# A change to a kernel

A Trainium2 kernel in raw Bass. Each change is traced through the code before it is run; then its result is given, and at the end why.

## The inputs

From the reference program:

~~~python
D_MODEL = 1024
BATCH = 1
SEQ = 256
DEPTH = 1
HEAD_DIM = 64
MIX_WIDTH = D_MODEL
FOX_WIDTH = MIX_WIDTH // 2
SB_WIDTH = MIX_WIDTH - FOX_WIDTH
N_FOX_HEADS = FOX_WIDTH // HEAD_DIM
N_SB_HEADS = SB_WIDTH // HEAD_DIM
IN_PROJ_WIDTH = 3 * FOX_WIDTH + 3 * SB_WIDTH + N_FOX_HEADS
Q_BLOCK = 128
N_MEM = 256
N_XATTN_HEADS = 4
XATTN_HEAD_DIM = D_MODEL // N_XATTN_HEADS
N_GROUPS = 4
EXPERTS_PER_GROUP = 4
N_EXPERTS = N_GROUPS * EXPERTS_PER_GROUP
TOP_K_IN_GROUP = 2
D_FF_EXPERT = D_MODEL // 4
EPS = 1e-6
DEPTH_2 = 2
GRID_W = 64
CTX_LEN = 256
F_GROUPS = 4
F_GROUP_DIM = D_MODEL // 16
F_WIDTH = F_GROUPS * F_GROUP_DIM
M_HEADS = 4
M_HEAD_DIM = 3 * D_MODEL // 32
M_WIDTH = M_HEADS * M_HEAD_DIM
M_CHUNK = 64
K_CONV = 5
A_HEADS = 4
A_NOPE = 64
A_ROPE = 32
A_V = 3 * D_MODEL // 32
A_WIDTH = A_HEADS * A_V
Q_LORA = D_MODEL // 4
KV_LORA = D_MODEL // 8
ROPE_THETA = 10000.0
MLP_HIDDEN = 4 * D_MODEL
MIX_WIDTH_2 = F_WIDTH + M_WIDTH + A_WIDTH
_drawn_inputs = setup_inputs
def setup_inputs(seed=0):
    out = dict(first_inputs(seed))
    for name, value in second_inputs(seed + 1).items():
        if name != "x":
            out[name + "_2"] = value
    return out
def setup_inputs(seed=0):
    import zlib
    import numpy as np
    out = dict(_drawn_inputs(seed))
    spreads = {}
    factors = {'norm_fox_out': 2.827,
     'norm_sb_out': 2.868,
     'norm_xattn': 8.0,
     'norm_mem': 8.0,
     'norm_ffn': 3.016,
     'b_router_group': 64.0,
     'b_router_expert': 6.702,
     'norm_final': 2.692,
     'g_norm1_2': 8.0,
     'g_norm2_2': 4.611,
     'g_mlstm_2': 27.814,
     'g_q_norm_2': 8.0,
     'g_kv_norm_2': 8.0}
    for name, (base, spread) in spreads.items():
        noise = np.random.default_rng([zlib.crc32(name.encode()), seed]).standard_normal(out[name].shape)
        drawn = base * np.exp(spread * noise) if base else spread * noise
        out[name] = __import__('jax').numpy.asarray(drawn.astype(out[name].dtype))
    for name, factor in factors.items():
        out[name] = (out[name] * factor).astype(out[name].dtype)
    return out
~~~

## The kernel

This version passes the check below. Parts that the changes do not touch are left out, as marked.

~~~python
from contextlib import ExitStack
import numpy as np
import concourse.bass as bass
from concourse import mybir
F32 = mybir.dt.float32
F32R = mybir.dt.float32r
ALU = mybir.AluOpType
ACT = mybir.ActivationFunctionType
AX_X = mybir.AxisListType.X
P = 128
D = 1024
KT = D // P
# ... lines 13 to 28 left out
AHEAD = 3
CTX, LAT, ALL = slice(0, T), slice(T, 2 * T), slice(0, 2 * T)
# ... lines 31 to 33 left out
LAYER_PIECES = 1 + N_IN2 + N_OUT2 + N_UPDN
# ... lines 35 to 43 left out
S_L = S_MOE + N_MOE
# ... lines 45 to 114 left out
N_CROWD = 3 * EG
GROUP_PIECES = 6 * EG
CROWD_AT = N_PIECES
def unit_pieces():
    order = [("gate", 0), ("up", 0)]
    for n in range(N_UNIT):
        if n + 1 < N_UNIT:
            order += [("gate", n + 1), ("up", n + 1)]
        order.append(("down", n))
    return order
MOE_ORDER = [(0, j) for j in range(GROUP_PIECES - 1)]
GU, DN = [], []
UNIT_DOWN = [S_MOE + 4 + 3 * a for a in range(N_UNIT - 1)]
for _e in range(N_CROWD + 1):
    if _e < N_CROWD:
        GU.append(S_MOE + len(MOE_ORDER))
        MOE_ORDER += [(1 + _e // EG, 6 * (_e % EG) + _j) for _j in range(4)]
    if _e == 0:
        UNIT_DOWN.append(S_MOE + len(MOE_ORDER))
        MOE_ORDER.append((0, GROUP_PIECES - 1))
    else:
        DN.append(S_MOE + len(MOE_ORDER))
        MOE_ORDER += [(1 + (_e - 1) // EG, 6 * ((_e - 1) % EG) + 4 + _j) for _j in range(2)]
assert len(MOE_ORDER) == N_MOE
N_MOD = 48
MOD_QK = 6
MOD_FOX = range(0, 8)
MOD_OUT, MOD_XQ, MOD_XO = 1, 3, 0
# ... lines 143 to 151 stand in the diff
        MOD_ORDER += [(1, 16 + 4 * _i + 2 * _j), (1, 17 + 4 * _i + 2 * _j), (0, MOD_LATE + 2 * _i + _j)]
MOD_ORDER += [(1, t) for t in range(8)] + [(1, t) for t in range(32, 48)] + [(1, t) for t in range(8, 16)]
UNITS = [("fox", h, None) for h in range(NF)] + [("xat", h, None) for h in range(NX)]
for _l in range(NL):
    if _l == 0:
        UNITS += [(f"mctx{_l}", h, None) for h in range(MH)]
    UNITS += [(f"mlat{_l}", h, q) for h in range(MH) for q in range(TB)]
UNIT0 = {}
for _i, _u in enumerate(UNITS):
    UNIT0.setdefault(_u[0], _i)
class Jobs:
    def __init__(self):
        self.first, self.engines, self.counted = {}, [], []
    def add(self, phase, count, engine, counted=True):
        self.first[phase] = len(self.engines)
        self.engines += [engine] * count
        self.counted += [counted] * count
    def number(self, phase, j=0):
        return self.first[phase] + j
    def full(self, n):
        return self.counted[: n + 1].count(True)
    def emptied(self, n):
        engine = self.engines[n]
        if engine.startswith("mlstm"):
            return "ml_sum", MH * (int(engine[-1]) + 1)
        return f"job_emptied_{engine}", self.engines[: n + 1].count(engine)
JOBS = Jobs()
for _phase, _count, _engine in [("qk", 8, "act"), ("v", 4, "act"), ("xkv", 8, "act"), ("out1", 4, "dve"),
# ... lines 180 to 191 left out
def build(nc, w_stream, mod_stream, c_rows, ml_dram, table_in, small_in, x_in, mem_in, ctx_in, out):
    with ExitStack() as stack:
        sems = {}
        def S(name):
            if name not in sems:
                sems[name] = stack.enter_context(nc.semaphore(name))
            return sems[name]
        base = (nc.sbuf_base + 31) // 32 * 32
        top = [0]
        def at(name, shape, off, dtype=F32):
            n = int(np.prod(shape[1:]))
            return nc.alloc_sbuf_tensor_at(name, list(shape), dtype, offset=base + 4 * off)
# ... lines 204 to 236 left out
        w0 = take(16464)
        assert base + 4 * top[0] <= nc.sbuf_top, (base + 4 * top[0], nc.sbuf_top)
# ... lines 239 to 274 left out
        mo = at("mo", [MD, MH, 512], w0 + 9808)
        va = at("va", [P, 4, 384], w0 + 11856)
        yfh = at("yfh", [P, 2, 512], w0 + 11856, F32R)
        pf = at("pf", [P, 2, 512], w0 + 13392)
        yf = pf
        yfl = at("yfl", [P, 2, 512], w0 + 13392, F32R)
        cq = at("cq", [P, 2, 512], w0 + 14416)
        ckv = at("ckv", [P, 512], w0 + 15440)
        kr = at("kr", [MD, 512], w0 + 15952)
        ya = at("ya", [MD, MH, 512], w0 + 14416)
        hh = at("hh", [P, MC, 512], w0, F32R)
        hl = at("hl", [P, MC, 512], w0 + 8192, F32R)
        rt = small[:, 96:224].rearrange("p (b c) -> p b c", b=TB)
        emax = small[:, 96:128].rearrange("p (d q h) -> p d q h", d=2, q=4)
        hden = small[:, 128:136].rearrange("p (d q) -> p d q", d=2)
        hvar = small[:, 136:140]
        hroot = small[:, 140:144]
        gsum, gcomb, eps2 = small[:, 232:240], small[:, 240:248], small[:, 248:249]
        prob = [sq[:, i, :] for i in range(2)]
        probT = [sq[:, 2 + i, :] for i in range(2)]
        fa = sq[:, 0:2, :].rearrange("p a (b c) -> p a b c", b=TB)
        rows = [rows_buf[32 * d:32 * d + MH] for d in range(2)]
        pair = [stack.enter_context(nc.psum_tensor(f"pair{i}", [P, 1024], F32)) for i in range(4)]
        bank = [pair[i // 2][:, 512 * (i % 2):512 * (i % 2) + 512] for i in range(8)]
        uh_f32 = at("uh_f32", [P, KT, 2 * T], uh_at)
        late_slot = [at("mod_w0", [P, 1024], lw_at), at("mod_w1", [P, 1024], sq_at + 2048)]
        late_c = at("mod_c", [P, 2, 1024], rows_at + 512)
        mod_w = [[uh_f32[:, 4 * k:4 * k + 4, CTX] for k in range(2)], [late_slot[k][:, :] for k in range(2)]]
        mod_c = [[uv[:, 4 * k:4 * k + 4, CTX] for k in range(2)], [late_c[:, k, :] for k in range(2)]]
# ... lines 304 to 312 stand in the diff
                return qk_w[g % 2], qk_c
            return (fox_w[g % 2], fox_c) if g < MOD_QK + len(MOD_FOX) else (mod_w[0][g % 2], mod_c[0])
        def tab(name, rows=P):
            a, n = COL[name]
            return table[0:rows, a:a + n]
        def ltab(name):
            a, n = LCOL[name]
            return lw[:, a:a + n]
        ident, ones = tab("ident"), tab("ones")
        row_ident = [ident[32 * d:32 * d + MH, 32 * d:32 * d + MH] for d in range(2)]
        m_ge = tab("m_ge").rearrange("p (k t) -> p k t", k=2)
        rt_bank = bank[JOBS.number("moe_y", 3) % 4]
        gate_banks = [bank[6], bank[JOBS.number("moe_y", 2) % 4]]
        turn_banks = [bank[JOBS.number("moe_y", 0) % 4], bank[JOBS.number("moe_y", 1) % 4], bank[6], bank[7]]
        rt_count, rt_rank, rt_root = rt_bank[:, 336:340], rt_bank[:, 340:348], rt_bank[:, 348:350]
        slot_of, slot_sums = bank[7][:, 0:T], bank[7][:, T:T + 24]
        slots = route[:, 64:82].rearrange("p (g c) -> p g c", g=3)
        tok_v = route[:, 48:60].rearrange("p (b c) -> p b c", b=TB)
        dest = route[:, 44:46].rearrange("p (b c) -> p b c", b=TB)
        lead_w = route[:, 32:40].rearrange("p (b c) -> p b c", b=TB)
        def tok_major(x, b, f):
            c = T + f % 2 * P
            return x[:, 4 * b + f // 2, c:c + P]
        def tok_chunk(x, c):
            return x[:, 2 * c:2 * c + 2, LAT]
        def crowd(g):
            return slice((g - 1) * P, g * P)
        TRI = [(0, 0), (1, 1), (0, 1)]
        def tri(c):
# ... lines 342 to 351 left out
        class Chain:
# ... lines 353 to 360 left out
            def end(self, turns):
                assert self.n - self.start == self.per, (self.n - self.start, self.per)
# ... lines 363 to 376 left out
        def ml_pair(l, h):
            return pair[mlb(l, 2 * (h % 2)) // 2][:, :].rearrange("p (d t) -> p d t", d=2)
# ... lines 379 to 438 left out
        def _(pool):
# ... lines 440 to 444 left out
            def load_c(dst):
                for k in range(2):
                    src = c_all[:, k * 1024:(k + 1) * 1024].to_broadcast([P, 1024])
                    if len(dst[k].shape) == 3:
                        src = src.rearrange("p (a b) -> p a b", a=4)
                    pool.dma_start(dst[k], src).then_inc(S("mod_c_in"), 16)
            def load_w(dst, g, first):
                if g >= first + 2:
                    pool.wait_ge(S("mod_used"), g - 1)
                src = mod_stream[g]
                if len(dst.shape) == 3:
                    src = src.rearrange("p (a b) -> p a b", a=4)
                pool.dma_start(dst, src).then_inc(S(f"mod_in{g % 2}"), 16)
            load_c(qk_c)
            for g in range(MOD_QK):
                load_w(qk_w[g % 2], g, 0)
            pool.wait_ge(S("u_v"), normed("mem")[1])
            pool.dma_start(res[:, :, CTX], ctx_in).then_inc(S("ctx_in"), 16)
            pool.wait_ge(S("job_full"), JOBS.full(JOBS.number("v", 3)))
            load_c(fox_c)
            for g in range(MOD_QK, MOD_QK + len(MOD_FOX)):
                load_w(fox_w[g % 2], g, 0)
            pool.wait_ge(S("job_full"), JOBS.full(JOBS.number("xkv", 7)))
            load_c(mod_c[0])
            for g in range(MOD_QK + len(MOD_FOX), MOD_IN):
                load_w(mod_w[0][g % 2], g, 0)
            pool.wait_ge(S("crowd_y_lo"), 3)
            load_w(in_w[1], MOD_IN + 1, MOD_IN)
# ... lines 473 to 482 stand in the diff
                    pool.wait_ge(S("ml_e"), 8)
                cols = lin_cols(l)
                pool.dma_start(rb(l, h, k, cols), ml_dram[l, :, h, cols].rearrange("(o d) t -> o d t", o=1)
                               .to_broadcast([P, 2, cols.stop - cols.start])).then_inc(S(f"rb_in{h}_{k}"), 16)
            for l in range(NL):
                cols = lin_cols(l)
                for d in range(2):
                    pool.wait_ge(S("ml_rows"), 2 * l + d + 1)
                    pool.dma_start(ml_dram[l, d], rows[d][:, 3, :]).then_inc(S("rows_out"), 16)
                pool.wait_ge(S("rows_out"), 32 * (l + 1))
                pool.wait_ge(S("gcol_full"), 2 * l + 2)
                for k in range(2):
                    row_load(l, 2, k)
                pool.wait_ge(S("job_full"), JOBS.full(JOBS.number(f"va_{l}", 3)))
                row_load(l, 0, 0)
                if l:
                    row_load(l, 3, 0)
                pool.wait_ge(S("sm_s"), UNIT0["mlat1"] if l == 0 else len(UNITS))
                pool.wait_ge(S("conv_done"), 8 * l + 8)
                for h, k in ((0, 1), (1, 0), (1, 1)):
                    row_load(l, h, k)
                if l:
                    row_load(l, 3, 1)
                else:
                    for k in range(2):
                        row_load(l, 3, k)
                for j in range(2):
                    pool.wait_ge(S("u_l"), U_AT[f"y_{l}"] + MH + j + 1)
                    for q in range(4):
                        for dst, src in ((uh, yfh), (ul, yfl)):
                            pool.tensor_copy(dst[MD:P, 4 * j + q, cols],
                                             src[32 * q:32 * q + 32, j, cols]).then_inc(S("y_moved"), 1)
# ... lines 515 to 522 stand in the diff
        def _(act):
            ch = Chain(act, "act_step")
            hi_at = [0]
            hi_end = [S_MOE]
            def hi_part(s, landed, used):
                act.wait_ge(S(f"piece_in{s}"), landed)
                if used is not None:
                    act.wait_ge(S("piece_used"), used)
                act.activation(wh[:, s, :], ring[:, s, :], ACT.Copy).then_inc(S("w_hi"), 1)
            def split(to):
                while hi_at[0] <= min(to, hi_end[0] - 1):
                    n = hi_at[0]
                    hi_part(n % RING, 16 * (n // RING + 1), n - 3 if n >= RING else None)
                    hi_at[0] += 1
            def split_turn(i, per, base, lo, hi):
                for j in range(lo, hi + 1):
                    n = base + j
                    hi_part(n % RING, i * (4 * per) + 16 * (n // RING + 1), i * per + (n - 3))
            def square(name, t, src, p, n, after=True):
                if t == 0 and name not in LOOPED:
                    dst = sq[0:p, 3, 0:n]
                else:
                    dst = sq[0:p, t % 2, 0:n]
                    if t >= 3:
                        act.wait_ge(S("norm_add"), ADD_AT[name] + t - 2)
                if len(src.shape) == 3:
                    dst = dst.rearrange("p (a t) -> p a t", a=src.shape[1])
                act.activation(dst, src, ACT.Square).then_inc(S("norm_sq"), 1)
            def root(name, p, n, width, dst=None, eps=None):
# ... lines 552 to 624 left out
            for i in range(NF + 1):
                if i < NF:
# ... lines 627 to 629 left out
                    if i == 0:
                        act.wait_ge(S("mod_used"), MOD_QK)
# ... lines 632 to 721 left out
            def crowd_out(g):
                act.wait_ge(S("crowd_y"), g)
                act.activation(xgh[:, :, crowd(g)], pair[3][:, :].rearrange("p (f t) -> p f t", f=KT),
# ... lines 725 to 775 left out
            for l in range(NL):
                cols = lin_cols(l)
                n = cols.stop - cols.start
                p0 = S_L + l * LAYER_PIECES + 1
                if l:
                    root(f"n1_{l}", P, 2 * T, D)
                round_mod(l, 0)
                for j in range(8):
                    split(p0 + j + AHEAD)
                    if l == 0 and j == 1:
                        for t in range(4):
                            square("fin1", t, res[:, 2 * t:2 * t + 2, LAT], P, 512)
                    if l == 0 and j == 5:
                        root("fin1", P, T, D, sq[:, 2, 0:T])
                    if j in (2, 3):
                        log1p_rows(rows[j - 2][:, 1, :], rows[j - 2][:, 2, :], "ml_f", 2 * l + j - 1, "ml_ln")
                    b = full(act, f"mqk_{l}", j)
                    if j == 7:
                        act.activation(kr[64:64 + RD, :], b[MD:MD + RD, :], ACT.Copy)
                    if j < 4 and l:
                        last = act.activation(qkp[:, j, 1, 2:258], b[0:MD, 0:T], ACT.Copy)
                    else:
                        last = act.activation(qkp[:, j, :, 2:258],
                                              b[0:MD, :].rearrange("p (s t) -> p s t", s=2), ACT.Copy)
                    emptied(last, "act")
                split(p0 + 11 + AHEAD)
                for j in range(4):
                    b = full(act, f"mv_{l}", j)
                    emptied(act.activation(mv[:, j, :, 0:MD], b[:, 0:384].rearrange("p (h d) -> p h d", h=MH), ACT.Copy),
                            "act")
# ... lines 806 to 821 stand in the diff
                    emptied(act.activation(cq[:, j, cols], b[:, 0:n], ACT.Copy), "act")
                split(p0 + 18 + AHEAD)
                b = full(act, f"ckv_{l}", 0)
                emptied(act.activation(ckv[:, :], b[:, :], ACT.Copy), "act")
                wait_emptied(act, f"ckv_{l}", 0)
                if l == 0:
                    for j in range(2):
                        square("cq_0", j, cq[:, j, :], P, 512)
                else:
                    square("cq_1", 0, cq[:, :, LAT], P, 512)
# ... lines 832 to 837 stand in the diff
                    act.activation(emax[:, d, :, :], bank[4 + d][:, 16:32].rearrange("p (a b) -> p a b", a=4),
                                   ACT.Exp, scale=-1.0)
                    act.activation(gcol[:, d, :, :], bank[4 + d][:, 0:16].rearrange("p (a b) -> p a b", a=4),
                                   ACT.Copy).then_inc(S("gcol_in"), 1)
                def spectrum(s, phase):
                    sc = slice(cols.start + s * T, cols.start + (s + 1) * T)
                    for ft in range(2):
                        b = full(act, f"{phase}{s}_{l}", ft)
                        if phase == "fa":
                            last = act.activation(fa[:, ft, :, :], b[:, :].rearrange("p (a t) -> p a t", a=2), ACT.Copy)
                        else:
                            last = act.activation(yf[:, ft, sc], b[:, 0:T], ACT.Copy)
                        emptied(last, "act")
                root(f"cq_{l}", P, n, 256)
                square(f"ckv_{l}", 0, ckv[:, :], P, 512)
                spectrum(0, "fa")
                if l:
                    root(f"ckv_{l}", P, 512, 128)
                spectrum(0, "fy")
                if l == 0:
                    root(f"ckv_{l}", P, 512, 128)
                    spectrum(1, "fa")
                    spectrum(1, "fy")
                for h in range(MH):
                    b = full(act, f"uq_{l}", h)
                    emptied(act.activation(qa[:, h, cols], b[0:MD, 0:n], ACT.Copy, scale=MD ** -0.5), "act")
                for h in range(MH):
                    b = full(act, f"kn_{l}", h)
                    emptied(act.activation(ka[0:64, h, :], b[0:64, :], ACT.Copy), "act")
# ... lines 867 to 930 left out
                for m in range(KT + lag):
                    if m < KT:
                        split(p0 + N_IN2 + min(m, KT - 2) + AHEAD)
# ... lines 934 to 936 left out
                split(p0 + N_IN2 + KT - 1 + AHEAD)
                root(f"n2_{l}", P, n, D)
                round_mod(l, 1)
                for half, name in enumerate("ab"):
                    pu = p0 + N_IN2 + N_OUT2 + half * 32
                    b0, f0 = JOBS.number(f"up{name}_{l}"), JOBS.full(JOBS.number(f"up{name}_{l}"))
                    h0 = (2 * l + half) * MC
# ... lines 944 to 960 left out
                    if half == 0:
# ... lines 962 to 986 left out
        def _(pe):
# ... lines 988 to 1392 left out
            for l in range(NL):
                cols = lin_cols(l)
                n = cols.stop - cols.start
                p0 = S_L + l * LAYER_PIECES + 1
# ... lines 1397 to 1405 left out
                if l == 0:
                    outs = [(lambda: bank[4], P, "ml_g_full"), (lambda: claim("mqk_0", 0)[0:MD, :], MD, "job_full"),
                            (lambda: claim("mqk_0", 1)[0:MD, :], MD, "job_full")]
                    parts(p0 - 1)
                    pe.wait_ge(S("w_lo"), p0 + 2)
                    def half(ready, cc, j, k):
                        o, m, _ = outs[j]
                        pe.wait_ge(S("u_l"), U_AT[ready] + k + 1)
                        return prod(o[:, cc], p0 - 1 + j, k, uh[:, k, cc], ul[:, k, cc], k == 0, k == KT - 1, m=m,
                                    skip_group_check=True)
                    for j in range(3):
                        outs[j] = (outs[j][0](),) + outs[j][1:]
                        for k in range(3):
                            half("c1_0", CTX, j, k)
                    for k in range(3, KT):
                        if k == 5:
                            norm("n1_0", P, T)
                        for j in range(3):
                            half("c1_0", CTX, j, k)
                    for k in range(KT):
                        for j in range(3):
                            if k == KT - 1 and j:
                                begun.append(p0 - 1 + j)
                            last = half("n1_0", LAT, j, k)
                            if k == KT - 1:
                                last.then_inc(S(outs[j][2]), 1)
                else:
                    b = [claim(f"mqk_{l}", j) for j in range(2)]
                    together(f"n1_{l}", p0 - 1, [(bank[4][:, :], P, ALL, True, "ml_g_full"),
                                                 (b[0][0:MD, 0:n], MD, cols, True, "job_full"),
                                                 (b[1][0:MD, 0:n], MD, cols, True, "job_full")])
                for j in range(2, 8):
                    if l == 0 and j == 4:
                        norm("fin1", P, T)
                    tiles_of(f"mqk_{l}", j, p0 + j, MD if j < 7 else P, cols if j < 4 else ALL)
                banks = [claim(f"mv_{l}", j) for j in range(4)]
                for s in range(4):
                    parts(p0 + 8 + s)
                    for tb in range(4):
                        for k in range(2):
                            t = slice(tb * P, (tb + 1) * P)
                            last = prod_t(banks[tb][:, 0:384], p0 + 8 + s, k * 384, 384, uh[:, 2 * s + k, t],
                                          ul[:, 2 * s + k, t], s + k == 0, s == 3 and k == 1)
                        if s == 3:
                            finish(last)
                for j in range(4):
                    tiles_of(f"mo_{l}", j, p0 + 12 + j, MD, cols)
                for j in range(2):
                    tiles_of(f"cq_{l}", j, p0 + 16 + j, P, cols)
                tiles_of(f"ckv_{l}", 0, p0 + 18, P, ALL)
                for j in range(2):
                    tiles_of(f"pf_{l}", j, p0 + 19 + j, P, cols)
                for d in range(2):
                    pe.wait_ge(S("ml_rows"), 2 * l + d + 1)
                    for kb in range(4):
                        for k, r in enumerate((0, 4)):
                            last = mm(bank[4 + d][:, 16 * k + kb * MH:16 * k + (kb + 1) * MH],
                                      rows[d][:, r, kb * P:(kb + 1) * P], row_ident[d], start=True, stop=True)
                    last.then_inc(S("gcol_full"), 1)
                cn = tab("cn").rearrange("p (b n) -> p b n", b=2)
                sn = tab("sn").rearrange("p (b n) -> p b n", b=2)
                def spectrum(s, phase):
                    c0 = cols.start + s * T
                    for ft in range(2):
                        b = claim(f"{phase}{s}_{l}", ft)
                        wait_emptied(pe, f"pf_{l}" if phase == "fa" else f"fa{s}_{l}", ft)
                        for nb in range(TB):
                            if phase == "fa":
                                last = mm(b[:, nb * T:(nb + 1) * T], pf[:, ft, c0 + nb * P:c0 + (nb + 1) * P],
                                          tab("cdsd"), start=True, stop=True)
                            else:
# ... lines 1477 to 1482 stand in the diff
                    spectrum(0, "fy")
                pe.wait_ge(S("norm_rstd"), NORM[f"cq_{l}"] + 1)
                norm(f"ckv_{l}", P, 512)
                if l == 0:
                    spectrum(1, "fa")
                    spectrum(1, "fy")
                else:
                    spectrum(0, "fy")
                pe.wait_ge(S("norm_out"), normed(f"cq_{l}")[1])
                pe.wait_ge(S(f"lw_in{l}"), 16)
                uq = ltab("uq").rearrange("p (k c) -> p k c", k=2)
                for h in range(MH):
                    b = claim(f"uq_{l}", h)
                    for k in range(2):
                        last = mm(b[0:MD, 0:n], uq[:, k, h * MD:(h + 1) * MD], cq[:, k, cols],
                                  start=(k == 0), stop=(k == 1))
                    finish(last)
                for h in range(MH + 1):
                    b = claim(f"rot_{l}", h)
                    if h < MH:
                        wait_emptied(pe, f"uq_{l}", h)
                    src = qa[:, h, LAT] if h < MH else kr[:, LAT]
                    finish(mm(b[0:MD, 0:T], tab("rot", MD), src, start=True, stop=True))
                pe.wait_ge(S("norm_out"), normed(f"ckv_{l}")[1])
                ukv = ltab("ukv")
                for h in range(MH):
                    b = claim(f"kn_{l}", h)
                    finish(mm(b[0:64, :], ukv[:, h * 64:(h + 1) * 64], ckv[:, :], start=True, stop=True))
# ... lines 1511 to 1563 left out
                s = p0 + N_IN2
# ... lines 1565 to 1590 left out
                for half, name in enumerate("ab"):
                    pu = p0 + N_IN2 + N_OUT2 + half * 32
                    b0 = JOBS.number(f"up{name}_{l}")
                    e_dve, e_act = JOBS.emptied(b0 - 1)[1], JOBS.emptied(b0)[1]
                    if half == 0:
# ... lines 1596 to 1602 left out
                    with pe.Fori(1 if half == 0 else 0, MC // 4) as i:
# ... lines 1604 to 1614 left out
                    ready = 2 + MC * (2 * l + half)
# ... lines 1616 to 1630 left out
        def _(dve):
# ... lines 1632 to 1638 left out
            def split(to):
                while lo_at[0] <= min(to, lo_end[0] - 1):
                    lo_part(lo_at[0] % RING, lo_at[0] + 1)
                    lo_at[0] += 1
# ... lines 1643 to 1728 left out
            def dot(l, k, which, out, spent_to):
                dve.tensor_tensor_reduce(out=spent_to, in0=mod_w[l][k], in1=mod_c[l][which], scale=1.0, scalar=0.0,
                                         op0=ALU.mult, op1=ALU.add, accum_out=out)
            def mod_last(l, k, which, out):
                return dve.tensor_tensor_reduce(out=mod_w[l][k], in0=mod_w[l][k], in1=mod_c[l][which], scale=1.0,
                                                scalar=0.0, op0=ALU.mult, op1=ALU.add, accum_out=out)
            def mod_tiles(n, spent_to):
                for _ in range(n):
                    g = mod_at[0]
                    k = g % 2
                    dve.wait_ge(S(f"mod_in{k}"), 16 * (g // 2 + 1))
                    if g:
                        dve.wait_ge(S("mod_used"), g)
                    if g in MOD_STAGES:
                        dve.wait_ge(S("mod_c_in"), 32 * (MOD_STAGES.index(g) + 1))
                    w, c = mod_buffers(g)
                    for which in (1, 0):
                        last = dve.tensor_tensor_reduce(out=w if which == 0 else spent_to, in0=w, in1=c[which], scale=1.0,
                                                        scalar=0.0, op0=ALU.mult, op1=ALU.add,
                                                        accum_out=modv[:, 2 * g + which:2 * g + which + 1])
                    last.then_inc(S("mod_used"), 1)
                    mod_at[0] += 1
            for s in range(8):
# ... lines 1752 to 1756 left out
                if s >= 5:
                    mod_tiles(1, spent[:, :, :])
# ... lines 1759 to 1761 left out
            for s in range(MOD_QK - 3):
                mod_tiles(1, spent[:, :, :])
# ... lines 1764 to 1779 left out
            for i in range(NF + 2):
# ... lines 1781 to 1784 left out
                if i in MOD_FOX:
                    mod_tiles(1, spent[:, :, :])
# ... lines 1787 to 1824 left out
            def add_to_res(phase, name, first, mods, gain, hi, lo, v):
                for s in range(4):
                    split(first + 2 * s + AHEAD)
                    if s < mods:
                        mod_tiles(1, spent[:, :, :])
# ... lines 1830 to 1844 left out
            for s in range(4):
                split(S_XQ + 2 * s + AHEAD)
                if s < MOD_XQ:
                    mod_tiles(1, spent[:, :, :])
# ... lines 1849 to 1960 left out
            dve.wait_ge(S("mod_used"), MOD_MOE)
# ... lines 1962 to 1966 left out
            dve.memset(modv[:, 2 * N_MOD:4 * N_MOD], 0.0).then_inc(S("macc_out"), 1)
# ... lines 1968 to 1983 left out
            for a in range(N_UNIT):
# ... lines 1985 to 1994 left out
                mod_tiles(MOD_UNIT[a], spent[:, :, :])
# ... lines 1996 to 2007 left out
            def crowd_out(g):
                dve.wait_ge(S("crowd_y_hi"), g)
                tt(xgl[:, :, crowd(g)], pair[3][:, :].rearrange("p (f t) -> p f t", f=KT), xgh[:, :, crowd(g)].bitcast(F32),
# ... lines 2011 to 2028 left out
            dve.wait_ge(S("mod_used"), MOD_IN)
# ... lines 2030 to 2058 left out
            def mod_bias(l, first=0, last=N_MOD, gains=range(2)):
                m = slice(2 * (N_MOD * l + first), 2 * (N_MOD * l + last))
                ch.link(tt(modv[:, m], modv[:, m], tab("b_mod")[:, m], ALU.add))
                for k2 in gains:
                    c = 2 * (l * 48 + 8 + 24 * k2)
                    ch.link(stt(gmod[:, 2 * l + k2, :], modv[:, c:c + 16], 1.0, tab(f"g{k2 + 1}_{l}"),
                                ALU.add, ALU.mult))
# ... lines 2066 to 2084 left out
            for l in range(NL):
                cols = lin_cols(l)
                n = cols.stop - cols.start
                p0 = S_L + l * LAYER_PIECES + 1
                norm_mod(l, 0)
                split(p0 + 3)
# ... lines 2091 to 2112 left out
                                                           data1=rr[:, src, r], initial=init, op0=op,
                                                           op1=ALU.bypass))
                    scan(2, 1, ALU.add)
                    ch.link(tt(rr[:, 0, :], rr[:, 0, :], rr[:, 2, :], ALU.subtract))
                    scan(3, 0, ALU.max)
                    ch.link(tt(rr[:, 4, :], rr[:, 2, :], rr[:, 3, :], ALU.add))
                    ts(rr[:, 3, :], rr[:, 3, :], -1.0, None, ALU.mult).then_inc(S("ml_rows"), 1)
                taps = tab(f"conv_{l}", MD).rearrange("p (h t) -> p h t", h=8)
                def conv(j):
                    wait_emptied(dve, f"mqk_{l}", j)
                    segs = slice(0, 2) if (l == 0 or j >= 4) else slice(1, 2)
                    cc = cols if j < 4 else ALL
                    o = qc[:, j, cc].rearrange("p (s t) -> p s t", t=T)
                    ch.link(ts(o, qkp[:, j, segs, 0:T], taps[:, j, 0:1], None, ALU.mult))
                    for t in range(1, 5):
                        last = stt(o, qkp[:, j, segs, t:t + T], taps[:, j, t:t + 1], o, ALU.mult, ALU.add)
                        if t < 4:
                            ch.link(last)
                    last.then_inc(S("conv_sum"), 1)
                for j in range(16):
                    split(p0 + j + AHEAD)
                    if j < 2:
                        gate_bias(j)
                    if 2 <= j < 10:
                        conv(j - 2)
                    if j in (11, 13):
                        gate_rows((j - 11) // 2)
                    if l == 0 and j == 1:
                        add_squares("fin1", 512)
# ... lines 2142 to 2153 stand in the diff
                split(p0 + 20 + AHEAD)
                g = tab(f"g_qn_{l}")
                dve.wait_ge(S("norm_rstd"), NORM[f"cq_{l}"] + 1)
                for j in range(2):
                    last = stt(cq[:, j, cols], cq[:, j, cols], g[:, j:j + 1], rstd[:, 0:n], ALU.mult, ALU.mult)
                last.then_inc(S("norm_out"), 1)
                dve.wait_ge(S("norm_rstd"), NORM[f"ckv_{l}"] + 1)
                stt(ckv[:, :], ckv[:, :], tab(f"g_kvn_{l}"), rstd[:, :], ALU.mult, ALU.mult).then_inc(S("norm_out"), 1)
                for h in range(MH + 1):
                    b = full(dve, f"rot_{l}", h)
                    o = qa[:, h, LAT] if h < MH else kr[:, LAT]
                    t1 = sq[0:MD, 2 + h // 2, (h % 2) * T:(h % 2 + 1) * T]
                    tt(t1, b[0:MD, 0:T], tab("sin", MD), ALU.mult)
                    ch.link(tt(o, o, tab("cos", MD), ALU.mult))
                    emptied(tt(o, o, t1, ALU.add), "dve")
                dve.wait_ge(S("job_emptied_dve"), JOBS.emptied(JOBS.number(f"rot_{l}", MH))[1])
                for h in range(MH):
                    last = dve.tensor_copy(ka[64:96, h, :], kr[64:96, :])
                last.then_inc(S("mla_keys"), 1)
                units = range(UNIT0["mctx0"], UNIT0["mlat1"]) if l == 0 else range(UNIT0["mlat1"], len(UNITS))
                for i in range(units.start, units.stop + 2):
                    if i < units.stop:
                        neg_max(i)
                        divide(i)
                    if i >= units.start + 2:
                        out_of(i - 2)
                dve.wait_ge(S("sm_out"), units.stop)
                def rest_y(i):
# ... lines 2182 to 2228 left out
                    stt(mo[:, h, cols], bank[6 + h % 2][0:MD, cols], gm[:, h:h + 1], mo[:, h, cols], ALU.mult,
                        ALU.mult).then_inc(S("u_v"), 1)
                def head_rest(h):
                    rest(f"y_{l}", MH + 2 + h,
                         [(ul[0:MD, MH + h, cols], mo[:, h, cols], uh[0:MD, MH + h, cols], None)])
                args(0, 0)
                for t, (h, kb) in enumerate(ML_STEPS):
                    if t + 1 < len(ML_STEPS):
                        args(*ML_STEPS[t + 1])
                    weigh(h, kb)
                    if h == 0 and kb < 3:
                        rest_y(2 * kb)
                        rest_y(2 * kb + 1)
                    if kb == 0 and h:
                        head_quot(h - 1)
                    if kb == 1 and h >= 2:
                        head_rest(h - 2)
                    if kb == 3 and h:
                        head_value(h - 1)
                head_quot(MH - 1)
                head_rest(MH - 2)
                head_value(MH - 1)
                head_rest(MH - 1)
                def gated(l, m, b, chunk):
                    for which, cc in ((1, CTX), (0, LAT)):
                        if l and which:
                            continue
                        c = 2 * (l * 48 + 8 * chunk + m) + which
# ... lines 2257 to 2273 stand in the diff
                    for j in range(2):
                        dve.memset(small[:, 94 + j:95 + j], 0.0).then_inc(S("hid_lo"), 1)
                for half, name in enumerate("ab"):
                    pu = p0 + N_IN2 + N_OUT2 + half * 32
                    h0 = (2 * l + half) * MC
                    split(pu + AHEAD - 1)
                    g0 = N_MOD + 24 * half
                    kept = 1 + 8 * half
                    def late_one(i, j):
                        if half == 0:
# ... lines 2284 to 2291 stand in the diff
                        mod_last(1, t % 2, 0, macc[:, j:j + 1]).then_inc(S("mod_used"), 1)
                        if half == 0 and j % 2:
                            late_gate(i, j // 2)
                    def late_gate(i, j):
                        t = 3 * j + 2
                        g = MOD_LATE + t
                        dve.wait_ge(S(f"mod_in{t % 2}"), i * 48 + 16 * (g // 2 + 1))
                        dve.wait_ge(S("mod_used"), i * 6 + g)
                        dot(1, t % 2, 1, macc[:, 2 * j + 5:2 * j + 6], pair[2][:, :])
                        mod_last(1, t % 2, 0, macc[:, 2 * j + 4:2 * j + 5]).then_inc(S("mod_used"), 1)
                    def late_one_keep(i):
                        if half == 0:
                            dve.wait_ge(S("mod_used"), i * 6 + (MOD_LATE + 6))
                            dve.tensor_copy(modv[:, bass.ds(i * 4 + 2 * MOD_LATE, 4)], macc[:, 4:8])
                        else:
                            dve.wait_ge(S("mod_used"), i * 4 + (g0 + 4))
                        dve.tensor_copy(modv[:, bass.ds(i * 8 + (2 * N_MOD + 32 + 32 * half), 8)]
                                        .rearrange("p (a b) -> p a b", b=2)[:, :, 0:1],
                                        macc[:, 0:4].rearrange("p (a b) -> p a b", b=1)).then_inc(S("macc_out"), 1)
                    def late_two(i, j):
                        g = g0 + 16 + j
                        dve.wait_ge(S(f"mod_in{j}"), i * 16 + 16 * (g // 2 + 1))
                        dve.wait_ge(S("mod_used"), i * 2 + g)
                        if j == 0:
                            dve.wait_ge(S("macc_out"), i + (kept + 4))
                        dot(1, j, 1, macc[:, 2 * j + 1:2 * j + 2], pair[2][:, :])
                        mod_last(1, j, 0, macc[:, 2 * j:2 * j + 1]).then_inc(S("mod_used"), 1)
                    def late_two_keep(i):
                        dve.wait_ge(S("mod_used"), i * 2 + (g0 + 18))
                        dve.tensor_copy(modv[:, bass.ds(i * 4 + (2 * N_MOD + 16 * half), 4)],
# ... lines 2322 to 2334 left out
                    if l == 0 and half == 0:
                        dve.wait_ge(S("macc_out"), 1 + 4)
                        mod_bias(0, MOD_LATE, N_MOD, ())
                    lo_at[0] = pu + MC + AHEAD
                    pd = pu + MC
                    nxt = ("n1_1" if l == 0 else "fin2") if half else None
                    b0, f0 = JOBS.number(f"dn{name}_{l}"), JOBS.full(JOBS.number(f"dn{name}_{l}"))
                    if nxt:
                        dve.wait_ge(S("hid_lo"), 2 + MC * (2 * l + half + 1))
# ... lines 2344 to 2379 left out
                    elif nxt:
# ... lines 2381 to 2386 left out
                        mod_bias(1)
# ... lines 2388 to 2402 left out
def pack(inputs):
# ... lines 2404 to 2435 left out
    for l in range(NL):
# ... lines 2437 to 2450 left out
        for half in range(2):
            slots += fm(f["w_up_2"][l], half * FF // 2, (half + 1) * FF // 2) + list(wd[half])
    assert len(slots) == N_PIECES
    for e in range(NE):
        both = np.concatenate([f["w_exp_gate"][0, e], f["w_exp_up"][0, e]], 1).reshape(4, 2, P, 512)
        slots += list(both.transpose(0, 2, 1, 3).reshape(4, P, PIECE)) + downs[e]
    stream = np.stack(slots)
    assert stream.shape == (N_PIECES + N_MOE, P, PIECE), stream.shape
# ... lines 2459 to 2484 left out
    for axis in range(2):
        pos = (t // 64 if axis == 0 else t % 64).astype(np.float32)
        for half in range(2):
            for i in range(nf):
                r = axis * 16 + half * 8 + i
                ang[r] = pos * freqs[i]
                other = axis * 16 + (1 - half) * 8 + i
                rot[64 + other, 64 + r] = -1.0 if half == 0 else 1.0
# ... lines 2493 to 2522 left out
        for i, row in enumerate((0, 64, 32, 96)):
# ... lines 2524 to 2545 left out
~~~

## The check

Each version is built for the chip and then run in the instruction-level simulator with its race detector on. The run must end, and the outputs must be finite and agree with the reference within bounds. A version can fail by a data race, a semaphore race, a deadlock, NaN or inf, wrong values, a read of memory that it has not written, or a refusal by the build. The simulator fills memory that was never written with NaN and refuses most reads of bytes that still belong to an earlier tile.

## Change 1, to the kernel above

~~~diff
--- before.py
+++ after.py
@@ -143,9 +143,10 @@
 MOD_MOE = MOD_QK + len(MOD_FOX) + MOD_OUT + MOD_XQ + MOD_XO
 MOD_UNIT = (0, 1, 1, 1, 1, 1, 1, 0)
 MOD_IN = MOD_MOE + sum(MOD_UNIT)
-MOD_LATE = MOD_IN + 16
-MOD_STAGES = (0, MOD_QK, MOD_QK + len(MOD_FOX), MOD_IN, MOD_LATE)
-assert MOD_STAGES[3:] == (24, 40)
+MOD_OUT2 = MOD_IN + 10
+MOD_LATE = MOD_OUT2 + 6
+MOD_STAGES = (0, MOD_QK, MOD_QK + len(MOD_FOX), MOD_IN, MOD_OUT2)
+assert (MOD_IN, MOD_LATE) == (24, 40)
 MOD_ORDER = [(0, t) for t in range(MOD_LATE)]
 for _i in range(4):
     for _j in range(2):
@@ -304,9 +305,11 @@
         fox_w = [uh_f32[:, 4 * k:4 * k + 4, LAT] for k in range(2)]
         fox_c = [uv[:, 4 * k:4 * k + 4, LAT] for k in range(2)]
         in_c = at("in_c", [P, 2, 1024], w0 + 11856)
-        in_w = [at("in_w0", [P, 1024], w0 + 13904)[:, :], late_slot[0][:, :]]
-        in_spent = at("in_spent", [P, 1024], w0 + 10832)
+        in_w = [at("in_w0", [P, 1024], w0)[:, :], late_slot[0][:, :]]
+        out_spent = at("out_spent", [P, 1024], w0 + 4160)
         def mod_buffers(g):
+            if g >= MOD_OUT2:
+                return mod_w[1][g % 2], mod_c[1]
             if g >= MOD_IN:
                 return in_w[g % 2], [in_c[:, k, :] for k in range(2)]
             if g < MOD_QK:
@@ -473,10 +476,11 @@
             sem, count = JOBS.emptied(JOBS.number("moe_y", 3))
             pool.wait_ge(S(sem), count)
             load_c([in_c[:, k, :] for k in range(2)])
+            pool.wait_ge(S("conv_sum"), 2)
             load_w(in_w[0], MOD_IN, MOD_IN)
-            for g in range(MOD_IN + 2, MOD_LATE):
+            for g in range(MOD_IN + 2, MOD_OUT2):
                 load_w(in_w[g % 2], g, MOD_IN)
-            pool.wait_ge(S("mod_used"), MOD_LATE)
+            pool.wait_ge(S("mod_used"), MOD_OUT2)
             pool.dma_start(lw[:, :], small_in[0]).then_inc(S("lw_in0"), 16)
             def row_load(l, h, k):
                 if l == 0 and h == 3:
@@ -515,8 +519,8 @@
                 if l + 1 < NL:
                     pool.wait_ge(S("job_full"), JOBS.full(JOBS.number(f"out_{l}", 0)))
                     load_c(mod_c[l + 1])
-                    for g in range(MOD_LATE, 2 * N_MOD):
-                        load_w(mod_w[l + 1][g % 2], g, MOD_LATE)
+                    for g in range(MOD_OUT2, 2 * N_MOD):
+                        load_w(mod_w[l + 1][g % 2], g, MOD_OUT2)
                     pool.wait_ge(S("mod_used"), (l + 2) * N_MOD)
                     pool.dma_start(lw[:, :], small_in[l + 1]).then_inc(S(f"lw_in{l + 1}"), 16)
         @block.scalar
@@ -806,16 +810,12 @@
                 for j in range(4):
                     split(p0 + 12 + j + AHEAD)
                     b = full(act, f"mo_{l}", j)
-                    if l == 0 and j == 2:
-                        act.wait_ge(S("mod_used"), MOD_IN + 11)
                     emptied(act.activation(mo[:, j, cols], b[0:MD, 0:n], ACT.Sigmoid), "act")
                 for j in range(8):
                     cc = cols if j < 4 else ALL
                     act.wait_ge(S("conv_sum"), 8 * l + j + 1)
                     act.activation(qc[:, j, cc], qc[:, j, cc], ACT.Silu).then_inc(S("conv_done"), 1)
                 act.preload_act_table_set("natural_log_exp_and_others")
-                if l == 0:
-                    act.wait_ge(S("mod_used"), MOD_LATE)
                 for j in range(2):
                     split(p0 + 16 + j + AHEAD)
                     b = full(act, f"cq_{l}", j)
@@ -832,6 +832,8 @@
                 for j in range(2):
                     split(p0 + 19 + j + AHEAD)
                     b = full(act, f"pf_{l}", j)
+                    if l == 0 and j == 0:
+                        act.wait_ge(S("mod_used"), MOD_OUT2)
                     emptied(act.activation(pf[:, j, cols], b[:, 0:n], ACT.Copy), "act")
                 for d in range(2):
                     act.wait_ge(S("gcol_full"), 2 * l + d + 1)
@@ -1477,6 +1479,8 @@
                                 mm(b[:, 0:T], fa[:, ft, nb, 0:P], cn[:, nb, :], start=(nb == 0), stop=False)
                                 last = mm(b[:, 0:T], fa[:, ft, nb, P:2 * P], sn[:, nb, :], start=False, stop=(nb == 1))
                         finish(last)
+                if l == 0:
+                    pe.wait_ge(S("mod_used"), MOD_OUT2)
                 norm(f"cq_{l}", P, n)
                 spectrum(0, "fa")
                 if l == 0:
@@ -2142,12 +2146,18 @@
                     if l == 0 and j == 10:
                         mod_bias(0, 16, MOD_IN, ())
                         dve.wait_ge(S("norm_rstd"), NORM["fin1"] + 1)
-                    if l == 0:
-                        mod_tiles(1, in_spent[:, :] if j < 11 else pair[3][:, :])
+                    if l == 0 and j >= 9:
+                        mod_tiles(1, pair[3][:, :])
                     if l == 0 and 10 <= j < 14:
                         for k in (2 * j - 20, 2 * j - 19):
                             stt(res[:, k, LAT], res[:, k, LAT], tab("g_fin1")[:, k:k + 1], sq[:, 2, 0:T], ALU.mult,
                                 ALU.mult).then_inc(S("fin1_tile"), 1)
+                split(p0 + 16 + AHEAD)
+                if l == 0:
+                    mod_tiles(1, pair[3][:, :])
+                split(p0 + 17 + AHEAD)
+                if l == 0:
+                    mod_tiles(2, pair[3][:, :])
                 split(p0 + 18 + AHEAD)
                 if l == 0:
                     add_squares("cq_0", 512)
@@ -2257,17 +2267,19 @@
                         src = b[:, cc] if l == 0 else b[:, 0:T]
                         last = stt(res[:, m, cc], src, modv[:, c:c + 1], res[:, m, cc], ALU.mult, ALU.add)
                     return last
-                if l == 0:
-                    dve.wait_ge(S("mod_used"), MOD_LATE)
-                    mod_bias(0, MOD_IN, MOD_LATE, (1,))
                 for m in range(KT):
                     split(p0 + N_IN2 + min(m, KT - 2) + AHEAD)
                     b = full(dve, f"out_{l}", m)
                     emptied(gated(l, m, b, 2), "dve")
+                    if l == 0 and m >= 2:
+                        mod_tiles(1, out_spent[:, :])
                     if m >= 2 + l:
                         add_square(f"n2_{l}", m - 1 - l, P, n)
                 for m in range(KT - 1 - l, KT):
                     add_square(f"n2_{l}", m, P, n)
+                if l == 0:
+                    dve.wait_ge(S("mod_used"), MOD_LATE)
+                    mod_bias(0, MOD_IN, MOD_LATE, (1,))
                 split(p0 + N_IN2 + KT - 1 + AHEAD)
                 norm_mod(l, 1)
                 if l == 0:
@@ -2284,8 +2296,6 @@
                             t, turn, g = j + j // 2, 6, MOD_LATE + j + j // 2
                         else:
                             t, turn, g = j, 4, g0 + j
-                        if half == 0 and j == 0:
-                            dve.wait_ge(S("mod_c_in"), 32 * len(MOD_STAGES))
                         dve.wait_ge(S(f"mod_in{t % 2}"), i * (8 * turn) + 16 * (g // 2 + 1))
                         if j == 0:
                             dve.wait_ge(S("macc_out"), i + kept)
~~~

### Trace

1. Hunks in order.
 - Constants: `MOD_OUT2` = 34, `MOD_LATE` = 40, stage list (0, 6, 14, 24, 34).
 - Buffers: `in_w[0]` moves to w0..w0+1024, `in_spent` goes, `out_spent` is w0+4160..5184. Tiles from 34 use `mod_w[1]`, `mod_c[1]`.
 - Pool: waits `conv_sum` 2 before loading tile 24, loads 26..33, waits `mod_used` 34, loads `lw`. Tiles 34 and up load after job `out_0` 0.
 - ACT: two `mod_used` waits removed, one (34) added before `pf`.
 - PE: `mod_used` 34 before `norm("cq_0")`.
 - DVE: tiles at j 9..15 and after two new splits, all into `pair[3]`. Tiles in the out loop at m 2..7 into `out_spent`. `mod_bias` moves after that loop. A `mod_c_in` wait is removed from `late_one`.

2. Tile count. j = 9..15 gives 7 (24..30), then 1 (31), then 2 (32, 33): the last is 33 = `MOD_OUT2` - 1. m = 2..7 gives 34..39, so `MOD_LATE` = 40 is reached. `mod_buffers` switches at exactly 34. `MOD_MOE` + sum(`MOD_UNIT`) is 18 + 6 = 24, as the assert says.

3. Load semaphores. Tile 24 waits `mod_in0` >= 16*13; its even predecessors 0..22 are 12 loads. Tile 26 loads after `mod_used` 25. Tiles 34 and 35 skip the `load_w` wait, but Pool already passed `mod_used` 34. Tile 36 waits 35, tile 39 waits 38, tile 40 waits 39. Only one load per parity is unconsumed, so two DMAs never mix counts on one semaphore. `mod_c_in` at tile 34 needs 32*5 = 160: five `load_c` calls of two DMAs each. The wait removed from `late_one` asked for the same 160, which DVE has by then.

4. Does the new `in_w[0]` hit live data? The declarations of `qkp` and its neighbours are left out. By its accesses a `qkp` row j is two segments with columns up to 260, thus 520 words; 8 rows are 4160, the start chosen for `out_spent`. If `qkp` starts at w0, the tile covers words 0..1023 of rows 0 and 1 (1040 words). `conv(j)` increments `conv_sum` on its t = 4 operation, after linked earlier reads, and `conv(1)` runs at DVE j = 3. Pool's `conv_sum` 2 therefore follows both rows' reads. Layer 1 pad columns must be rewritten anyway, since `hh` covers w0.

5. Next users of these bytes. `in_c` is w0+11856..13904 and overlaps `pf` (from 13392); ACT waits `mod_used` 34 before the first `pf` copy. `cq` starts at 14416, past both `in_c` and the new `in_w[0]`, so its removed wait protects nothing now. `mo` spans 9808..11856; only the deleted `in_spent` (10832) overlapped it. Later ACT copies (`qa`, `ka`) follow the `pf` wait in ACT program order.

6. The removed ACT wait also ordered `square("cq_0")` against DVE reads of `sq`. The DVE operations at j 10..13 read `sq[:, 2]`. Squares write `sq[:, t % 2]`, or `sq[:, 3]` for an unlooped t = 0, never slice 2. The adds of `fin1` precede PE's norm, which `root("fin1")` on ACT had to await. What `root` of `cq_0` writes is left out; it follows the `pf` wait.

7. Is `pair[3]` free at j = 9? It used to be written from j = 11, after the j = 10 wait on `norm_rstd`. The new first write precedes that wait, and the `fin1` norm may well sit in bank 6 or 7. The Trainium skill's PSUM page states that two engines on one bank and quadrant at once raise an error. At j = 9, `conv(7)` first runs `wait_emptied(dve, "mqk_0", 7)`. ACT empties job 7 after `root("fin1", ...)` at its j = 5. The root's body is left out, but its bank read is an ACT instruction in front of the job 7 copy on a strict FIFO, and `root` has later steps to chain before its result is used. The PE write precedes that read. No printed line leaves the norm bank open at this point.

8. End of the `pair[3]` use. The next printed norm on PE is `cq_0`, now behind `pe.wait_ge(S("mod_used"), MOD_OUT2)`. In between, PE uses claimed banks (job number mod 4) and `bank[4 + d]`. No bank 6 or 7 appears. Consecutive tiles wait `mod_used` g, which orders the spent writes.

9. Could the new waits close a cycle? ACT at `pf` waits for tile 33, which DVE runs after `split(p0 + 20)`. ACT made that piece's high part in `cq` j = 1, earlier. That part waits `piece_used` p0+17, meaning PE finished the `cq_0` 0 piece p0+16; DVE split that piece at j = 13. PE's `ml_rows` waits are met at DVE j 11 and 13. DVE `add_squares("cq_0")` comes after tile 33, and the ACT squares of `cq_0` precede the ACT wait. Pool's `conv_sum` wait needs nothing from Pool's later work. No cycle.

10. Out phase. Pool starts tiles 34 and up after `out_0` job 0, the same trigger as the former late loads into the same slots, so `lw` and `late_c` are overwritten no earlier. DVE at m = 2 waits for tile 34; Pool needs only job 0 and no DVE step after it. PE claims return through `emptied` before each tile.

11. Does `out_spent` overwrite bytes in use? Words 4160..5184 look like the start of `qc` (declaration left out). PE's mLSTM matmuls reading `qc` come before the `out` jobs, matmuls complete in order, and DVE has passed `full` for `out_0` 2. The other candidate is `hh` rows 8..10, written by the up phase, which needs `norm_mod(0, 1)`, later on DVE.

12. `mod_bias(0, 24, 40, (1,))` was needed before the out loop only if `gated` reads it. `gated` uses 2*(16 + m), tiles 16..23, biased at j = 10. Chunks 3 and 4 are first needed by `norm_mod(l, 1)`, printed after the moved lines. The `mod_used` 40 wait comes first, and `ch.link` covers `gmod`.

13. The new DVE operations keep the old form: SBUF inputs, and output to PSUM fp32 or SBUF fp32 of 1024 columns. `out_spent` matches the `[P, 1024]` shape of `mod_w[1]`.

14. Weighing. No fault follows from the printed lines. The riskiest access is the j = 9 write to `pair[3]` before the `norm_rstd` wait, held by `wait_emptied` of `mqk_0` 7. Next is tile 24 over `qkp`, held by `pool.wait_ge(S("conv_sum"), 2)`. The remaining risk lies in the unseen layout. The forecast is a pass.

Verdict before the run: it passes the check (chance of passing: 85 in 100).

### Result

The version passed the check. It also gave the right result on a Trainium2 chip.

## Why change 1 passed

A near version failed with a data race:

~~~text
PsumBankConflict: PSUM bank conflict (core 0): PE WRITE(pair3) and the earlier DVE WRITE(pair3) both use PSUM bank 7, partitions 0-31, and nothing orders them: the earlier instruction is DVE instruction #784 and engine PE is only synchronized with DVE instructions through #779.
[cut]
~~~

From that version to this one:

~~~diff
--- before.py
+++ after.py
@@ -307,4 +307,5 @@
         in_c = at("in_c", [P, 2, 1024], w0 + 11856)
         in_w = [at("in_w0", [P, 1024], w0)[:, :], late_slot[0][:, :]]
+        out_spent = at("out_spent", [P, 1024], w0 + 4160)
         def mod_buffers(g):
             if g >= MOD_OUT2:
@@ -1479,4 +1480,6 @@
                                 last = mm(b[:, 0:T], fa[:, ft, nb, P:2 * P], sn[:, nb, :], start=False, stop=(nb == 1))
                         finish(last)
+                if l == 0:
+                    pe.wait_ge(S("mod_used"), MOD_OUT2)
                 norm(f"cq_{l}", P, n)
                 spectrum(0, "fa")
@@ -2270,5 +2273,5 @@
                     emptied(gated(l, m, b, 2), "dve")
                     if l == 0 and m >= 2:
-                        mod_tiles(1, pair[2][:, :])
+                        mod_tiles(1, out_spent[:, :])
                     if m >= 2 + l:
                         add_square(f"n2_{l}", m - 1 - l, P, n)
~~~

The tightest place is `pair[3]`. DVE now runs tiles 31, 32 and 33 with `mod_tiles(1, pair[3][:, :])` and `mod_tiles(2, pair[3][:, :])` just before `split(p0 + 18 + AHEAD)`. Each call writes 1024 fp32 columns over banks 6 and 7. PE then reaches `norm("cq_0")`. The passing version orders the two with `pe.wait_ge(S("mod_used"), MOD_OUT2)`: the count 34 arrives only after tile 33's last instruction, behind every write of `pair[3]` on DVE's FIFO queue.

The near version lacked that wait. Its message names a PE write of `pair3`, bank 7, partitions 0-31, against DVE #784, with PE synchronized only through #779. Likely #784 is a spent write of one of the last tiles and the PE write belongs to the `cq_0` norm. That norm's body is left out, so the message supplies the bank. The other differing lines moved the out loop's spent output from `pair[2]` to `out_spent`; `pair[2]` is not the memory named.

The rule, from the message and the PSUM page, is that two engines must not access one bank and quadrant unordered. The page reports a hardware error and mostly dropped DVE writes for real overlaps. The spent data is discarded, but the error or damage to the norm would remain; the near version on a chip is not run.

The trace in hindsight. Step 8 decided it: it placed the `cq_0` norm behind `pe.wait_ge(S("mod_used"), MOD_OUT2)`, the line that the near version lacked. Step 14 ranked the j = 9 write as riskiest, while the near run points to the last tiles. Step 9 did not trace the new PE wait by itself; the run shows that it closes no cycle.

Steps 4 and 11 rested on inferred starts of `qkp` and `qc`, and steps 6 and 7 on the left-out body of `root`. The pass leaves no fault there in the simulator, and the chip run gave the right result, but neither proves the guessed layout.

To carry over. When discarded outputs of DVE work are moved later into a PSUM pair, find PE's next write to either of its banks and check that PE waits for the last of those DVE instructions, even though nobody reads the discarded data.
